# Two-layer transformer trunk with four gated attention branches and an MLP

A Trainium2 kernel in raw Bass, and a series of changes to it. Each change is traced through the code, then its result is given.

Every compute engine runs a hardware loop over `DEPTH` layers, and semaphores whose counts keep growing from layer to layer order the engines. Weight chunks arrive in `raw`; the scalar engine rounds each into `w_hi`, the vector engine stores the remainder in `w_lo`, and `split_product` forms high-high, high-low and low-high matmuls. For each gate the tensor engine fills a bank of `bank_w`, the scalar engine writes a tanh into a slot of `big`, and the vector engine's `branch` multiplies the branch output by one plus that value and sums into `mix`. The factor 0.5 that turns one plus tanh into a sigmoid is applied when `mix` is split into `act_hi` and `act_lo` for the output projection. The MLP squares a ReLU and splits the square in the same way, with two alternating buffers.

## The inputs

The reference program's inputs, by name, type and shape:

~~~text
x: float32 [1, 256, 1024]
norm1_g: float32 [2, 1024]
w_in: float32 [2, 1024, 2144]
w_gate: float32 [2, 1024, 4096]
b_gate: float32 [2, 4096]
a_q_norm_g: float32 [2, 64]
a_k_norm_g: float32 [2, 64]
b_rel_bias: float32 [2, 4, 15, 31]
c_sink: float32 [2, 4]
d_q_norm_g: float32 [2, 192]
d_kv_norm_g: float32 [2, 128]
d_w_uq: float32 [2, 192, 384]
d_w_ukv: float32 [2, 128, 512]
w_branch: float32 [2, 4, 256, 1024]
w_o: float32 [2, 1024, 1024]
norm2_g: float32 [2, 1024]
w_ff1: float32 [2, 1024, 4096]
w_ff2: float32 [2, 4096, 1024]
final_g: float32 [1024]
~~~

## The kernel

This version passes the check below. Parts that the changes do not touch are left out, as marked.

~~~python
from contextlib import ExitStack
import numpy as np
import concourse.bass as bass
from concourse import mybir
F32 = mybir.dt.float32
F32R = mybir.dt.float32r
ALU = mybir.AluOpType
ACT = mybir.ActivationFunctionType
AX = mybir.AxisListType.X
P = 128
D = 1024
SEQ = 256
T = SEQ // P
KD = D // P
DEPTH = 2
GRID_W = 64
ROWS = SEQ // GRID_W
HD = 64
H = 4
NB = 4
NA_ROWS, NA_COLS = 8, 16
BIAS_ROW = 2 * NA_COLS - 1
WINDOW = 128
QR, KVR, ROPE = 192, 128, 32
DQ = HD + ROPE
D_FF = 4 * D
EPS = 1e-6
MASKED = -1e30
AQ, AK, AV, BQ, BK, BV, CQ, CK, CV, DCQ, DCKV, DKR, IN_W = np.cumsum(
    [0, 256, 128, 128, 256, 256, 256, 256, 128, 128, QR, KVR, ROPE]).tolist()
IN_N = 8
IN_C = IN_W // IN_N
GATE_N = 4 * NB
Y_AFTER = {4 * n + 6: n for n in range(NB - 1)}
FF_N = D_FF // 256
CHUNKS = [("in", j) for j in range(IN_N)]
for _i in range(GATE_N):
    CHUNKS.append(("gate", _i))
    if _i in Y_AFTER:
        CHUNKS.append(("y", Y_AFTER[_i]))
# ... lines 41 to 44 left out
NC = len(CHUNKS)
POS = {name: c for c, name in enumerate(CHUNKS)}
RAW, RING = 2, 4
AHEAD = 2
WMAX = KD * IN_C
assert NC % RING == 0 and NC % RAW == 0
W_JOBS = []
for _i in range(GATE_N):
    W_JOBS.append(("gate", _i, 0))
    if _i in Y_AFTER:
        W_JOBS += [("y", Y_AFTER[_i], q) for q in range(4)]
W_JOBS += [("y", NB - 1, q) for q in range(4)]
W_AT = {job: k for k, job in enumerate(W_JOBS)}
HEADS = [(n, hh if n % 2 else (hh % 2) * 2 + hh // 2, hh // 2, hh % 2) for n in range(NB) for hh in range(H)]
NH = len(HEADS)
X_AT = {
# ... lines 61 to 64 left out
X_JOBS = list(X_AT)
X_STEP = {at: name for name, at in X_AT.items()}
NX = len(X_JOBS)
G1, G2, BG, GQ, GKV = 0, KD, 2 * KD, 2 * KD + NB * KD, 2 * KD + NB * KD + 2
NCOL = GKV + 1
C_ID = 0
C_RA = C_ID + P
C_RD = C_RA + 2 * T * HD
C_DIST = C_RD + 2 * T * ROPE
C_WIN = C_DIST + T * SEQ
C_FLIP = C_WIN + GRID_W
C_N = C_FLIP + P
DVE_LINKS, POOL_LINKS = 74, 8
def constants():
    tok = np.arange(SEQ)
    def rot(pos, half):
        inv = np.power(np.float32(10000.0), -np.arange(half, dtype=np.float32) / np.float32(half))
        ang = (pos.astype(np.float32)[:, None] * inv).astype(np.float32).astype(np.float64)
        c, s = np.cos(ang).astype(np.float32), np.sin(ang).astype(np.float32)
        return np.concatenate([c, c], 1), np.concatenate([-s, s], 1)
    rc, rs = rot(tok // GRID_W, HD // 4)
    cc, cs = rot(tok % GRID_W, HD // 4)
    dc, ds = rot(tok, ROPE // 2)
    dist = np.abs(tok[:, None] - tok[None, :]).astype(np.float32)
    dist[dist > WINDOW] = -MASKED
    col = np.arange(P) % GRID_W
    first = np.clip(col[::-1] - NA_COLS // 2, 0, GRID_W - NA_COLS)[:, None]
    kc = np.arange(GRID_W)[None, :]
    window = np.where((kc >= first) & (kc < first + NA_COLS), 0.0, MASKED).astype(np.float32)
    def tiles(a):
        return a.reshape(T, P, -1).transpose(1, 0, 2).reshape(P, -1)
    parts = [np.eye(P, dtype=np.float32), tiles(np.concatenate([rc, cc], 1)), tiles(np.concatenate([rs, cs], 1)),
             tiles(dc), tiles(ds), tiles(dist), window, np.eye(P, dtype=np.float32)[::-1] * HD ** 0.5]
    table = np.ascontiguousarray(np.concatenate(parts, 1), dtype=np.float32)
    assert table.shape == (P, C_N)
    return table
def trunk_kernel(nc, x, norm1_g, w_in, w_gate, b_gate, a_q_norm_g, a_k_norm_g, b_rel_bias, c_sink,
# ... lines 102 to 104 left out
    with ctx:
        def sb(name, shape, dt=F32):
            return ctx.enter_context(nc.sbuf_tensor(name, shape, dt))
        def ps(name, shape):
            return ctx.enter_context(nc.psum_tensor(name, shape, F32))
        def sem(name):
            return ctx.enter_context(nc.semaphore(name))
        raw = sb("raw", [P, RAW, WMAX])
        w_hi = sb("w_hi", [P, RING, WMAX], F32R)
        w_lo = sb("w_lo", [P, RING, WMAX], F32R)
        xs = sb("xs", [P, T, D])
        act_hi = sb("act_hi", [P, KD, SEQ], F32R)
        act_lo = sb("act_lo", [P, KD, SEQ], F32R)
        qkv = sb("qkv", [P, T, IN_W])
        big = sb("big", [P, 8, 512])
        h = big[:, 0:4, :].rearrange("p a b -> p (a b)").rearrange("p (t d) -> p t d", t=T)
        relu = [big[:, 4 + b, :] for b in range(2)]
        sq = [big[:, 6 + b, :] for b in range(2)]
        bias = sb("bias", [P, H, T * SEQ])
        bias_flat = bias[:, :, :].rearrange("p a b -> p (a b)")
        qd = bias_flat[:, 0:T * H * DQ].rearrange("p (t h d) -> p t h d", t=T, h=H)
        kd = bias_flat[:, T * H * DQ:2 * T * H * DQ].rearrange("p (t h d) -> p t h d", t=T, h=H)
        part_hi = sb("part_hi", [P, 2, 2, SEQ], F32R)
        part_lo = sb("part_lo", [P, 2, 2, SEQ], F32R)
        qk_ab = sb("qk_ab", [P, 8, SEQ])
        qk_c = sb("qk_c", [P, 3, SEQ])
        qT = {0: qk_ab[:, 0:2, :], 1: qk_ab[:, 3:5, :], 2: qk_c[:, 0:2, :], 3: qk_ab[:, 0:4, :]}
        kT = {0: qk_ab[:, 2:3, :], 1: qk_ab[:, 5:7, :], 2: qk_c[:, 2:3, :], 3: qk_ab[:, 4:8, :]}
        prob = sb("prob", [P, 2, T, SEQ])
        probT = sb("probT", [P, 2, T, SEQ])
        mix = sb("mix", [P, 4, 512])
        scratch = mix[:, :, :].rearrange("p a b -> p (a b)")
        tmp = sb("tmp", [P, 512])
        vd = sb("vd", [P, T, H, HD])
        cq_order = vd[:, :, :, :].rearrange("p t h d -> p t (h d)")
# ... lines 140 to 144 left out
        vec_all = sb("vec_all", [P, DEPTH * NCOL])
        vec = sb("vec", [P, NCOL])
        gain_qk = sb("gain_qk", [P, 2, HD])
        sink = sb("sink", [P, H])
# ... lines 149 to 185 left out
        rows_landed = sem("rows_landed")
        rows_clear = sem("rows_clear")
        rows_turned = sem("rows_turned")
        half_ready = sem("half_ready")
# ... lines 190 to 203 left out
        bias_ready = sem("bias_ready")
        nsink_ready = sem("nsink_ready")
        ss_a_ready = sem("ss_a_ready")
        rs_a_ready = sem("rs_a_ready")
        ss_d_ready = sem("ss_d_ready")
        rs_d_ready = sem("rs_d_ready")
        a_ready = sem("a_ready")
        lat_ready = sem("lat_ready")
        cq_ready = sem("cq_ready")
        d_ready = sem("d_ready")
        x_turned = sem("x_turned")
        x_evac = sem("x_evac")
        gate_tanh = sem("gate_tanh")
        scored = sem("scored")
        top_ready = sem("top_ready")
        exp_ready = sem("exp_ready")
        prob_ready = sem("prob_ready")
        prob_turned = sem("prob_turned")
        probT_ready = sem("probT_ready")
        pv_done = sem("pv_done")
        o_hi_ready = sem("o_hi_ready")
        o_lo_ready = sem("o_lo_ready")
        y_done = sem("y_done")
        y_read = sem("y_read")
        mix_ready = sem("mix_ready")
        mix_hi_ready = sem("mix_hi_ready")
        mix_lo_ready = sem("mix_lo_ready")
        acc_done = sem("acc_done")
        relu_ready = sem("relu_ready")
# ... lines 233 to 238 left out
        def f32(ap):
            return ap.bitcast(F32)
        def chunk_cols(c):
            return WMAX if CHUNKS[c][0] == "in" else 2048
        def split_view(buf, c):
            return buf[:, c % RING, 0:chunk_cols(c)]
        def k_view(buf, c, k):
            return split_view(buf, c).rearrange("p (k n) -> p k n", k=k)
        def lo_count(l, c):
            return l * NC + (c + 1 + RAW)
        def used_count(l, c):
            return l * NC + (c + 1 + RING)
# ... lines 251 to 255 left out
            def one(ap, l):
                return ap[bass.ds(l, 1)]
# ... lines 258 to 286 left out
        def _(pool):
            link = [0]
            def chained(ins, l):
                link[0] += 1
                ins.then_inc(pool_link, 1)
                pool.wait_ge(pool_link, l * POOL_LINKS + (link[0]))
            nc.gpsimd.memset(neg_half[:, :], -0.5)
            nc.gpsimd.memset(neg_one[:, :], -1.0)
# ... lines 295 to 300 left out
            def inverse_root(dst, src, inv_width, l):
                n = src.shape[-1]
                if inv_width is not None:
                    chained(nc.gpsimd.tensor_tensor(src, src, inv_width, ALU.mult), l)
                chained(nc.gpsimd.tensor_tensor(src, src, eps[:, 0:n], ALU.add), l)
                return nc.gpsimd.tensor_tensor(dst, src, neg_half[:, 0:n], ALU.pow)
            def norm(k, l):
                for t in range(T):
                    pool.wait_ge(mean_ready, k * T + (t + 1))
                    inverse_root(rstd[:, t:t + 1], mean[:, t:t + 1], None, l).then_inc(rstd_ready, 1)
            with pool.Fori(0, DEPTH) as l:
                norm(2 * l, l)
# ... lines 313 to 319 left out
                pool.wait_ge(sink_landed, l * 16 + 16)
                nc.gpsimd.tensor_tensor(nsink[:, :], sink[:, :], neg_one[:, :], ALU.mult).then_inc(nsink_ready, 1)
                pool.wait_ge(ss_a_ready, l + 1)
                inverse_root(rs_a[:, :, :].rearrange("p t h -> p (t h)"), ss_a[:, :, :].rearrange("p t h -> p (t h)"),
# ... lines 324 to 337 left out
                nc.gpsimd.tensor_tensor(rows, rows, window.unsqueeze(1).to_broadcast([P, H * T * ROWS, GRID_W]),
                                        ALU.add).then_inc(bias_ready, 1)
                pool.wait_ge(ss_d_ready, l + 1)
                inverse_root(rs_d[:, :, :].rearrange("p t h -> p (t h)"), ss_d[:, :, :].rearrange("p t h -> p (t h)"),
# ... lines 342 to 349 left out
        def _(act):
            act.dma_start(cst[:, :], table).then_inc(cst_landed, 16)
            act.wait_ge(rows_clear, 1)
            for l in range(DEPTH):
                r = l * NCOL
# ... lines 355 to 358 left out
            def split_hi(c, l):
                if c >= NC:
                    return
                act.wait_ge(landed[c % RAW], l * (NC // RAW * 32) + (c // RAW + 1) * 32)
                act.wait_ge(w_used, l * NC + (c + 1))
                nc.scalar.activation(split_view(w_hi, c), raw[:, c % RAW, 0:chunk_cols(c)],
                                     ACT.Copy).then_inc(w_hi_ready, 1)
            def square_sum(k):
                for t in range(T):
                    act.wait_ge(x_ready, k * T + (t + 1))
                    nc.scalar.activation(h[:, t, :], xs[:, t, :], ACT.Square, scale=float(D) ** -0.5,
                                         accum_out=mean[:, t:t + 1]).then_inc(mean_ready, 1)
            def turned_hi(k, gain):
                for kc in range(KD):
                    act.wait_ge(h_turned, k * 4 + (kc // 2 + 1))
                    src = turn_banks[kc // 2][:, (kc % 2) * SEQ:(kc % 2 + 1) * SEQ]
                    nc.scalar.activation(act_hi[:, kc, :], src, ACT.Copy,
                                         scale=vec[:, gain + kc:gain + kc + 1]).then_inc(h_hi_ready, 1)
            def evac(step, l):
                name = X_STEP.get(step)
# ... lines 379 to 397 left out
                elif name in ("ukv0", "ukv1"):
                    t = int(name[-1])
                    kv = bank_x[:, :].rearrange("p (h m d) -> p h m d", h=H, m=2)
                    nc.scalar.activation(kd[:, t, :, 0:HD], kv[:, :, 0, :], ACT.Copy)
                    ins = nc.scalar.activation(vd[:, t, :, :], kv[:, :, 1, :], ACT.Copy)
                else:
                    to = (qT if name[1] == "q" else kT)[3]
                    b = int(name[-1])
                    ins = nc.scalar.activation(to[0:DQ, 2 * b:2 * b + 2, :], x2[0:DQ, :, :], ACT.Copy)
                ins.then_inc(x_evac, 1)
            def exps(i, l):
# ... lines 409 to 413 left out
                if n == 2:
                    act.wait_ge(sink_landed, l * 16 + 16)
                    nc.scalar.activation(esink[:, b, :], ntop[:, b, :], ACT.Exp, bias=sink[:, hd:hd + 1])
                scale = (DQ if n == 3 else HD) ** -0.5
                for t in range(T):
                    ins = nc.scalar.activation(prob[:, b, t, :], bank_acc[:, b, t * SEQ:(t + 1) * SEQ], ACT.Exp,
                                               bias=ntop[:, b, t:t + 1], scale=scale, accum_out=psum_p[:, b, t:t + 1])
                ins.then_inc(exp_ready, 1)
            def probT_evac(i, l):
                b = i % 2
                act.wait_ge(prob_turned, l * NH + (i + 1))
                if i >= 2:
                    act.wait_ge(pv_done, l * NH + (i - 1))
                nc.scalar.activation(probT[:, b, :, :].rearrange("p t s -> p (t s)"), bank_acc[:, 2 + b, :],
                                     ACT.Copy).then_inc(probT_ready, 1)
            def heads_hi(i, l):
                n, _, blk, half = HEADS[i]
                if half == 0:
                    return
                act.wait_ge(pv_done, l * NH + (i + 1))
                if n >= 2:
                    act.wait_ge(w_used, used_count(l, POS["y", n - 2]))
                nc.scalar.activation(part_hi[:, n % 2, blk, :], bank_o[:, blk * SEQ:(blk + 1) * SEQ],
                                     ACT.Copy).then_inc(o_hi_ready, 1)
            def gate(i, l):
                act.wait_ge(w_used, used_count(l, POS["gate", i]))
                if i >= 8:
                    act.wait_ge(y_read, l * 16 + (i - 7))
                bank = bank_w[:, W_AT["gate", i, 0] % 2, :]
                for d in range(2):
                    ins = nc.scalar.activation(big[:, i % 8, d * SEQ:(d + 1) * SEQ], bank[:, d * SEQ:(d + 1) * SEQ],
                                               ACT.Tanh, bias=vec[:, BG + 2 * i + d:BG + 2 * i + d + 1], scale=0.5)
                ins.then_inc(gate_tanh, 1)
            def mlp(i, l, k):
                b = k % 2
                act.wait_ge(w_used, l * NC + (i * 2 + (POS["f1", 1] - 1 + RING)) if k > 0 else used_count(l, POS["f1", 0]))
                nc.scalar.activation(relu[b], bank_w[:, b, :], ACT.Relu).then_inc(relu_ready, 1)
                act.wait_ge(relu_ready, l * FF_N + i + 1)
                nc.scalar.activation(part_hi[:, b, :, :].rearrange("p k s -> p (k s)"), relu[b],
                                     ACT.Square).then_inc(u_hi_ready, 1)
            with act.Fori(0, DEPTH) as l:
                split_hi(0, l)
                square_sum(2 * l)
                split_hi(1, l)
                turned_hi(2 * l, G1)
                for j in range(IN_N):
# ... lines 460 to 463 left out
                    nc.scalar.activation(qkv[:, 0, j * IN_C:(j + 1) * IN_C], bank_w[:, 0, 0:IN_C],
                                         ACT.Copy).then_inc(in_act, 1)
                evac((-1, 0), l)
                for i in range(NH + 3):
# ... lines 468 to 472 left out
                    if i >= 3:
                        heads_hi(i - 3, l)
                    if i < GATE_N:
                        split_hi(POS["gate", i] + AHEAD, l)
                        gate(i, l)
                    evac((i, 1), l)
                    if i in Y_AFTER:
                        split_hi(POS["y", Y_AFTER[i]] + AHEAD, l)
                split_hi(POS["y", NB - 1] + AHEAD, l)
                for q in range(4):
                    act.wait_ge(mix_ready, l * 4 + (q + 1))
                    nc.scalar.activation(act_hi[:, 2 * q:2 * q + 2, :].rearrange("p k s -> p (k s)"), mix[:, q, :],
                                         ACT.Copy, scale=0.5).then_inc(mix_hi_ready, 1)
                for c in range(2):
                    split_hi(POS["o", c] + AHEAD, l)
                split_hi(POS["o", 2] + AHEAD, l)
                split_hi(POS["o", 3] + AHEAD, l)
                square_sum(2 * l + 1)
                turned_hi(2 * l + 1, G2)
                for i in range(FF_N):
                    split_hi(POS["f1", i] + AHEAD, l)
                    mlp(i, l, i)
                    if i:
                        split_hi(POS["f2", i - 1] + AHEAD, l)
            square_sum(2 * DEPTH)
        @block.vector
        def _(dve):
            link = [0]
            def chained(ins, l):
                link[0] += 1
                ins.then_inc(dve_link, 1)
                dve.wait_ge(dve_link, l * DVE_LINKS + link[0])
            nc.vector.memset(vec_rows[:, :], 0.0).then_inc(rows_clear, 1)
            dve.sem_inc(w_lo_ready, RAW)
            for t in range(T):
                dve.wait_ge(x_landed, 16 * T)
                dve.sem_inc(x_ready, 1)
            dve.wait_ge(rows_turned, 1)
            nc.vector.tensor_copy(vec_all[:, :], bank_x[:, 0:DEPTH * NCOL]).then_inc(rows_clear, 1)
            dve.wait_ge(rows_clear, 2)
            gate_bias = vec_all[:, :].rearrange("p (l c) -> p l c", l=DEPTH)[:, :, BG:BG + NB * KD]
            nc.vector.tensor_scalar(gate_bias, gate_bias, 0.5, None, ALU.mult).then_inc(rows_clear, 1)
            dve.wait_ge(rows_clear, 3)
            def split_lo(c, l):
                if c >= NC:
                    return
                dve.wait_ge(w_hi_ready, l * NC + (c + 1))
                nc.vector.tensor_tensor(split_view(w_lo, c), raw[:, c % RAW, 0:chunk_cols(c)], f32(split_view(w_hi, c)),
                                        ALU.subtract).then_inc(w_lo_ready, 1)
            def scale_x(k):
                for t in range(T):
                    dve.wait_ge(rstd_ready, k * T + (t + 1))
                    nc.vector.tensor_scalar(h[:, t, :], xs[:, t, :], rstd[:, t:t + 1], None, ALU.mult).then_inc(h_ready, 1)
            def turned_lo(k, gain):
                for kc in range(KD):
                    dve.wait_ge(h_hi_ready, k * KD + (kc // 2 * 2 + 2))
                    src = turn_banks[kc // 2][:, (kc % 2) * SEQ:(kc % 2 + 1) * SEQ]
                    nc.vector.scalar_tensor_tensor(out=act_lo[:, kc, :], in0=src, scalar=vec[:, gain + kc:gain + kc + 1],
                                                   in1=f32(act_hi[:, kc, :]), op0=ALU.mult,
                                                   op1=ALU.subtract).then_inc(h_lo_ready, 1)
            def residual(k, last_chunk, l):
                for t in range(T):
                    if t == 0:
                        dve.wait_ge(acc_done, l * 2 + (k + 1))
                    else:
                        dve.wait_ge(w_used, used_count(l, POS[last_chunk]))
                    for m in range(2):
                        xv = xs[:, t, m * 512:(m + 1) * 512]
                        ins = nc.vector.tensor_tensor(xv, xv, bank_acc[:, 2 * t + m, :], ALU.add)
                    ins.then_inc(x_ready, 1)
            qk_a = scratch[:, 0:T * 384].rearrange("p (t c) -> p t c", t=T)
            rot_a = scratch[:, T * 384:2 * T * 384].rearrange("p (t c) -> p t c", t=T)
            def a_squares(l):
                dve.wait_ge(in_act, l * IN_N + 2)
                dve.wait_ge(in_dve, l * IN_N + 2)
                chained(nc.vector.tensor_tensor(qk_a, qkv[:, :, AQ:AV], qkv[:, :, AQ:AV], ALU.mult), l)
                nc.vector.tensor_reduce(ss_a[:, :, :].rearrange("p t h -> p (t h)"),
                                        qk_a.rearrange("p t (h d) -> p (t h) d", d=HD), AX, ALU.add).then_inc(ss_a_ready, 1)
            def a_norm(l):
                dve.wait_ge(rs_a_ready, l + 1)
                dve.wait_ge(gains_landed, l * 32 + 32)
                dve.wait_ge(in_dve, l * IN_N + 2)
                for t in range(T):
                    src, dst = (v[:, t, :].rearrange("p (h d) -> p h d", d=HD) for v in (qkv[:, :, AQ:AV], qk_a))
                    for a, b, step, to in ((0, 4, 2, 0), (1, 4, 2, 2), (4, 6, 1, 4)):
                        scale = rs_a[:, t, a:b:step]
                        ins = nc.vector.tensor_tensor(dst[:, to:to + 2, :], src[:, a:b:step, :],
                                                      scale.unsqueeze(2).to_broadcast([P, 2, HD]), ALU.mult)
# ... lines 561 to 567 left out
            def a_rotate(l):
# ... lines 569 to 581 left out
                chained(ins, l)
                nc.vector.tensor_tensor(qkv[:, :, AQ:AV], qk_a, rot_a, ALU.add).then_inc(a_ready, 1)
            sq_d = scratch[:, 0:T * (QR + KVR)].rearrange("p (t c) -> p t c", t=T)
            def c_order(l):
                dve.wait_ge(in_act, l * IN_N + IN_N)
                dve.wait_ge(in_dve, l * IN_N + IN_N)
                for t in range(T):
                    ins = nc.vector.tensor_copy(cq_order[:, t].rearrange("p (g u d) -> p g u d", g=2, u=2),
                                                qkv[:, t, CQ:CK].rearrange("p (u g d) -> p g u d", u=2, g=2))
                ins.then_inc(cq_ready, 1)
            def d_squares(l):
                dve.wait_ge(in_act, l * IN_N + IN_N)
                dve.wait_ge(a_ready, l + 1)
                dve.wait_ge(in_dve, l * IN_N + IN_N)
                chained(nc.vector.tensor_tensor(sq_d, qkv[:, :, DCQ:DKR], qkv[:, :, DCQ:DKR], ALU.mult), l)
                nc.vector.tensor_reduce(ss_d[:, :, 0], sq_d[:, :, 0:QR], AX, ALU.add)
                nc.vector.tensor_reduce(ss_d[:, :, 1], sq_d[:, :, QR:QR + KVR], AX, ALU.add).then_inc(ss_d_ready, 1)
            def d_norm(l):
                dve.wait_ge(rs_d_ready, l + 1)
                for t in range(T):
                    for k, (a, b) in enumerate(((DCQ, DCKV), (DCKV, DKR))):
                        v = qkv[:, t, a:b]
                        ins = nc.vector.tensor_scalar(v, v, rs_d[:, t, k:k + 1], None, ALU.mult)
                ins.then_inc(lat_ready, 1)
            def d_rotate(l):
# ... lines 607 to 612 left out
                for s in range(2):
# ... lines 614 to 616 left out
                    nc.vector.tensor_tensor(rk[:, :, a], k[:, :, b], sin_d[:, :, a], ALU.mult)
                ins = nc.vector.tensor_tensor(krot[:, :, :], k, cos_d, ALU.mult)
                chained(ins, l)
                nc.vector.tensor_tensor(q, q, cos_d.unsqueeze(2).to_broadcast([P, T, H, ROPE]), ALU.mult)
                ins = nc.vector.tensor_tensor(krot[:, :, :], krot[:, :, :], rk, ALU.add)
                chained(ins, l)
                chained(nc.vector.tensor_tensor(q, q, rq, ALU.add), l)
                nc.vector.tensor_copy(kd[:, :, :, HD:DQ], krot[:, :, :].unsqueeze(2).to_broadcast([P, T, H, ROPE])).then_inc(d_ready, 1)
            def maxima(i, l):
# ... lines 626 to 628 left out
                dve.wait_ge(scored, l * NH + (i + 1))
                scale = (DQ if n == 3 else HD) ** -0.5
                if n == 2:
                    slope = 2.0 ** (-8.0 * (hd + 1) / H)
                    chained(nc.vector.scalar_tensor_tensor(out=s, in0=dist, scalar=-slope / scale, in1=s,
                                                           op0=ALU.mult, op1=ALU.add), l)
                chained(nc.vector.tensor_reduce(top[:, b, :], s.rearrange("p (t s) -> p t s", t=T), AX, ALU.max), l)
                if n == 2:
                    dve.wait_ge(nsink_ready, l + 1)
                    ins = nc.vector.scalar_tensor_tensor(out=ntop[:, b, :], in0=top[:, b, :], scalar=-scale,
                                                         in1=nsink[:, hd:hd + 1].to_broadcast([P, T]),
                                                         op0=ALU.mult, op1=ALU.min)
                else:
                    ins = nc.vector.tensor_scalar(ntop[:, b, :], top[:, b, :], -scale, None, ALU.mult)
                ins.then_inc(top_ready, 1)
            def normalise(i, l):
                n, _, _, _ = HEADS[i]
                b = i % 2
                dve.wait_ge(exp_ready, l * NH + (i + 1))
                if n == 2:
                    chained(nc.vector.tensor_tensor(psum_p[:, b, :], psum_p[:, b, :], esink[:, b, :], ALU.add), l)
                chained(nc.vector.reciprocal(rsum[:, b, :], psum_p[:, b, :]), l)
                for t in range(T):
                    ins = nc.vector.tensor_scalar(prob[:, b, t, :], prob[:, b, t, :], rsum[:, b, t:t + 1], None, ALU.mult)
                ins.then_inc(prob_ready, 1)
            def heads_lo(i, l):
                n, _, blk, half = HEADS[i]
                if half == 0:
                    return
                dve.wait_ge(o_hi_ready, l * (NH // 2) + (i // 2 + 1))
                nc.vector.tensor_tensor(part_lo[:, n % 2, blk, :], bank_o[:, blk * SEQ:(blk + 1) * SEQ],
                                        f32(part_hi[:, n % 2, blk, :]), ALU.subtract).then_inc(o_lo_ready, 1)
            def branch(n, l):
                dve.wait_ge(gate_tanh, l * GATE_N + (4 * n + 4))
                for q in range(4):
                    if q < 3:
                        dve.wait_ge(y_done, l * 12 + (3 * n + q + 1))
                    else:
                        dve.wait_ge(w_used, used_count(l, POS["y", n]))
                    y = bank_w[:, W_AT["y", n, q] % 2, :]
                    g = big[:, (4 * n + q) % 8, :]
                    if n == 0:
                        nc.vector.scalar_tensor_tensor(out=mix[:, q, :], in0=g, scalar=1.0, in1=y, op0=ALU.add,
                                                       op1=ALU.mult).then_inc(y_read, 1)
                        continue
                    nc.vector.scalar_tensor_tensor(out=tmp[:, :], in0=g, scalar=1.0, in1=y, op0=ALU.add,
                                                   op1=ALU.mult).then_inc(y_read, 1)
                    dve.wait_ge(y_read, l * 16 + (4 * n + q + 1))
                    ins = nc.vector.tensor_tensor(mix[:, q, :], mix[:, q, :], tmp[:, :], ALU.add)
                    if n == NB - 1:
                        ins.then_inc(mix_ready, 1)
                        dve.wait_ge(mix_ready, l * 4 + (q + 1))
                    else:
                        chained(ins, l)
            def mlp(i, l, k):
                b = k % 2
                dve.wait_ge(relu_ready, l * FF_N + i + 1)
                chained(nc.vector.tensor_tensor(sq[b], relu[b], relu[b], ALU.mult), l)
                dve.wait_ge(u_hi_ready, l * FF_N + i + 1)
                nc.vector.tensor_tensor(part_lo[:, b, :, :].rearrange("p k s -> p (k s)"), sq[b],
                                        f32(part_hi[:, b, :, :].rearrange("p k s -> p (k s)")),
                                        ALU.subtract).then_inc(u_lo_ready, 1)
            with dve.Fori(0, DEPTH) as l:
                chained(nc.vector.tensor_copy(vec[:, :], vec_all[:, bass.ds(l * NCOL, NCOL)]), l)
                split_lo(0, l)
                scale_x(2 * l)
                split_lo(1, l)
                turned_lo(2 * l, G1)
                for j in range(IN_N):
                    split_lo(j + AHEAD, l)
                    dve.wait_ge(w_used, used_count(l, j))
                    nc.vector.tensor_copy(qkv[:, 1, j * IN_C:(j + 1) * IN_C], bank_w[:, 1, 0:IN_C]).then_inc(in_dve, 1)
# ... lines 701 to 704 left out
                    if j == 4:
                        a_rotate(l)
                c_order(l)
                for i in range(NH + 3):
                    if 1 <= i <= NH:
                        maxima(i - 1, l)
                    if i < GATE_N:
                        split_lo(POS["gate", i] + AHEAD, l)
                    if i >= 3:
                        heads_lo(i - 3, l)
                    if 1 <= i <= NH:
                        normalise(i - 1, l)
                    if i == 2:
                        d_squares(l)
                    if i == 4:
                        d_norm(l)
                    if i == 10:
                        d_rotate(l)
                    if i in Y_AFTER:
                        split_lo(POS["y", Y_AFTER[i]] + AHEAD, l)
                        branch(Y_AFTER[i], l)
                split_lo(POS["y", NB - 1] + AHEAD, l)
                branch(NB - 1, l)
                for q in range(4):
                    dve.wait_ge(mix_hi_ready, l * 4 + (q + 1))
                    v = act_hi[:, 2 * q:2 * q + 2, :].rearrange("p k s -> p (k s)")
                    nc.vector.scalar_tensor_tensor(out=act_lo[:, 2 * q:2 * q + 2, :].rearrange("p k s -> p (k s)"),
                                                   in0=mix[:, q, :], scalar=0.5, in1=f32(v), op0=ALU.mult,
                                                   op1=ALU.subtract).then_inc(mix_lo_ready, 1)
                for c in range(4):
                    split_lo(POS["o", c] + AHEAD, l)
                residual(0, ("o", 3), l)
                scale_x(2 * l + 1)
                turned_lo(2 * l + 1, G2)
                for i in range(FF_N):
                    split_lo(POS["f1", i] + AHEAD, l)
                    mlp(i, l, i)
                    if i:
                        split_lo(POS["f2", i - 1] + AHEAD, l)
                residual(1, ("f2", FF_N - 1), l)
                used = link[0]
            assert used == DVE_LINKS, used
            dve.wait_ge(final_g_landed, 16)
            for t in range(T):
                dve.wait_ge(rstd_ready, 2 * T * DEPTH + t + 1)
                nc.vector.scalar_tensor_tensor(out=h[:, t, :], in0=xs[:, t, :], scalar=rstd[:, t:t + 1],
                                               in1=scratch[:, 0:D], op0=ALU.mult, op1=ALU.mult).then_inc(h_ready, 1)
        @block.tensor
        def _(pe):
# ... lines 754 to 758 left out
            def split_product(dst, sides, start, stop):
                for k, (s_hi, s_lo, m_hi, m_lo) in enumerate(sides):
                    first, last = start and k == 0, stop and k == len(sides) - 1
                    nc.tensor.matmul(dst, s_hi, m_hi, start=first, stop=False)
                    nc.tensor.matmul(dst, s_hi, m_lo, start=False, stop=False)
                    ins = nc.tensor.matmul(dst, s_lo, m_hi, start=False, stop=last)
                return ins
            def turn_h(k):
                for t in range(T):
                    pe.wait_ge(h_ready, k * T + (t + 1))
                    for kc in range(KD):
                        at = (kc % 2) * SEQ + t * P
                        ins = nc.tensor.transpose(turn_banks[kc // 2][:, at:at + P], h[:, t, kc * P:(kc + 1) * P], ident)
                        if t == T - 1 and kc % 2 == 1:
                            ins.then_inc(h_turned, 1)
            def small(step, l):
                name = X_STEP.get(step)
                if name is None:
                    return
                k = X_JOBS.index(name)
# ... lines 779 to 821 left out
            def scores(i, l):
# ... lines 823 to 835 left out
                for t in range(T):
                    keys = slice(t * SEQ, (t + 1) * SEQ)
                    if n == 1:
                        nc.tensor.matmul(bank_acc[:, b, keys], flip, bias[:, hd, keys], start=True, stop=False)
                    ins = nc.tensor.matmul(bank_acc[:, b, keys], q[:, t * P:(t + 1) * P], k, start=(n != 1), stop=True)
                ins.then_inc(scored, 1)
            def turn_prob(i, l):
                b = i % 2
                pe.wait_ge(prob_ready, l * NH + (i + 1))
                if i >= 2:
                    pe.wait_ge(probT_ready, l * NH + (i - 1))
                for kt in range(T):
                    for t in range(T):
                        at = kt * SEQ + t * P
                        ins = nc.tensor.transpose(bank_acc[:, 2 + b, at:at + P], prob[:, b, t, kt * P:(kt + 1) * P], ident)
                ins.then_inc(prob_turned, 1)
# ... lines 852 to 860 left out
                        a = {0: AV + half * HD, 1: BV + hd * HD, 2: CV + half * HD}[n]
                        v = qkv[:, kt, a:a + HD]
                    ins = nc.tensor.matmul(bank_o[half * HD:(half + 1) * HD, blk * SEQ:(blk + 1) * SEQ], v,
                                           probT[:, i % 2, kt, :], start=(kt == 0), stop=(kt == T - 1))
                ins.then_inc(pv_done, 1)
            def bank_free(job, l):
                k = W_AT[job]
                if k < 2:
                    pe.wait_ge((in_act, in_dve)[k], l * IN_N + IN_N)
                    return
                kind, n, q = W_JOBS[k - 2]
                if kind == "gate":
                    pe.wait_ge(gate_tanh, l * GATE_N + (n + 1))
                else:
                    pe.wait_ge(y_read, l * 16 + (4 * n + q + 1))
            def feature_blocks(bank, c):
                hi, lo = k_view(w_hi, c, KD), k_view(w_lo, c, KD)
                for d in range(2):
                    sides = [(hi[:, kc, d * P:(d + 1) * P], lo[:, kc, d * P:(d + 1) * P], act_hi[:, kc, :], act_lo[:, kc, :])
                             for kc in range(KD)]
                    ins = split_product(bank[:, d * SEQ:(d + 1) * SEQ], sides, True, True)
                ins.then_inc(w_used, 1)
            def gate(i, l):
                bank_free(("gate", i, 0), l)
                pe.wait_ge(w_lo_ready, lo_count(l, POS["gate", i]))
                feature_blocks(bank_w[:, W_AT["gate", i, 0] % 2, :], POS["gate", i])
            def branch(n, l):
                c = POS["y", n]
                pe.wait_ge(w_lo_ready, lo_count(l, c))
                pe.wait_ge(o_lo_ready, l * (NH // 2) + (2 * n + 2))
                hi, lo = k_view(w_hi, c, 2), k_view(w_lo, c, 2)
                for q in range(4):
                    bank_free(("y", n, q), l)
                    for d in range(2):
                        f = slice((2 * q + d) * P, (2 * q + d + 1) * P)
                        sides = [(hi[:, k, f], lo[:, k, f], part_hi[:, n % 2, k, :], part_lo[:, n % 2, k, :]) for k in range(2)]
                        ins = split_product(bank_w[:, W_AT["y", n, q] % 2, d * SEQ:(d + 1) * SEQ], sides, True, True)
                    ins.then_inc(y_done if q < 3 else w_used, 1)
            def token_sum(c, a_hi, a_lo, t, start, stop):
                hi, lo = k_view(w_hi, c, 2), k_view(w_lo, c, 2)
                tok = slice(t * P, (t + 1) * P)
                for m in range(2):
                    sides = [(a_hi[:, k, tok], a_lo[:, k, tok], hi[:, k, m * 512:(m + 1) * 512], lo[:, k, m * 512:(m + 1) * 512])
                             for k in range(2)]
                    ins = split_product(bank_acc[:, 2 * t + m, :], sides, start, stop)
                return ins
            def mlp_in(i, l, k):
                b = k % 2
                if k >= 2:
                    pe.wait_ge(relu_ready, l * FF_N + i - 1)
                c = POS["f1", k]
                pe.wait_ge(w_lo_ready, lo_count(l, c))
                feature_blocks(bank_w[:, b, :], c)
            def mlp_out(i, l, k):
                c = POS["f2", k]
                pe.wait_ge(w_lo_ready, lo_count(l, c))
                pe.wait_ge(u_lo_ready, l * FF_N + i + 1)
                for t in range(T):
                    ins = token_sum(c, part_hi[:, k % 2], part_lo[:, k % 2], t, k == 0, k == FF_N - 1)
                    if k == FF_N - 1 and t == 0:
                        ins.then_inc(acc_done, 1)
                ins.then_inc(w_used, 1)
            with pe.Fori(0, DEPTH) as l:
# ... lines 924 to 952 left out
                for c in range(4):
                    pe.wait_ge(mix_lo_ready, l * 4 + (c + 1))
                    pe.wait_ge(w_lo_ready, lo_count(l, POS["o", c]))
                    ins = token_sum(POS["o", c], act_hi[:, 2 * c:2 * c + 2], act_lo[:, 2 * c:2 * c + 2], 0, c == 0, c == 3)
# ... lines 957 to 967 left out
_INS = ["x", "norm1_g", "w_in", "w_gate", "b_gate", "a_q_norm_g", "a_k_norm_g", "b_rel_bias", "c_sink", "d_q_norm_g",
        "d_kv_norm_g", "d_w_uq", "d_w_ukv", "w_branch", "w_o", "norm2_g", "w_ff1", "w_ff2", "final_g"]
def kernel(**inputs):
    import concourse.bacc as bacc
    from concourse.bass_utils import run_bass_kernel_spmd
    nc = bacc.Bacc("TRN2", target_bir_lowering=False, num_devices=1)
    arrays = {f"in_{n}": np.ascontiguousarray(inputs[n]) for n in _INS}
    arrays["in_table"] = constants()
    args = [nc.dram_tensor(n, a.shape, mybir.dt.from_np(a.dtype), kind="ExternalInput").ap() for n, a in arrays.items()]
    args.append(nc.dram_tensor("out_y", (1, SEQ, D), F32, kind="ExternalOutput").ap())
    trunk_kernel(nc, *args)
    r = run_bass_kernel_spmd(nc, [arrays], core_ids=[0])
    return r.results[0]["out_y"]
~~~

## The check

Each version is built for the chip and then run in the instruction-level simulator with its race detector on. The run must end, and the outputs must be finite and agree with the reference within bounds. A version can fail by a data race (a PSUM bank conflict among them), a semaphore race, a deadlock, NaN or inf, wrong values, a read of memory that it has not written, or a refusal by the build. The simulator fills memory that was never written with NaN and refuses most reads of bytes that still belong to an earlier tile.

## Change 1, to the kernel above

~~~diff
--- before.py
+++ after.py
@@ -668,11 +668,9 @@
                     y = bank_w[:, W_AT["y", n, q] % 2, :]
                     g = big[:, (4 * n + q) % 8, :]
                     if n == 0:
-                        nc.vector.scalar_tensor_tensor(out=mix[:, q, :], in0=g, scalar=1.0, in1=y, op0=ALU.add,
-                                                       op1=ALU.mult).then_inc(y_read, 1)
+                        nc.vector.tensor_tensor(mix[:, q, :], y, g, ALU.mult).then_inc(y_read, 1)
                         continue
-                    nc.vector.scalar_tensor_tensor(out=tmp[:, :], in0=g, scalar=1.0, in1=y, op0=ALU.add,
-                                                   op1=ALU.mult).then_inc(y_read, 1)
+                    nc.vector.tensor_tensor(tmp[:, :], y, g, ALU.mult).then_inc(y_read, 1)
                     dve.wait_ge(y_read, l * 16 + (4 * n + q + 1))
                     ins = nc.vector.tensor_tensor(mix[:, q, :], mix[:, q, :], tmp[:, :], ALU.add)
                     if n == NB - 1:
~~~

The change replaces the fused add-one-and-multiply in the vector engine's `branch` with a plain product of `y` and `g`, for the first branch and the later ones. Two things are to be checked: whether the product of `y` and the value left in `big` is the gated branch at the scale the later 0.5 expects, and whether `y_read` still follows the last read of that `bank_w` bank and `big` slot.

The scalar engine's `gate` applies `ACT.Tanh` with `scale=0.5` and a bias that setup has halved, so a slot of `big` holds t = tanh((z + b) / 2), between -1 and 1. The sigmoid of z + b is 0.5 (1 + t). The 0.5 comes later: the copy into `act_hi` has `scale=0.5` and the subtraction into `act_lo` has `scalar=0.5`. So `mix` has to hold the sum of (1 + t) y over the branches. The new product `nc.vector.tensor_tensor(mix[:, q, :], y, g, ALU.mult)` and the one into `tmp` give t y. Each of the four branches falls short by 0.5 y after the split, and where t is negative the contribution has the opposite sign.

The product still reads both `y` and `g` and still raises `y_read`. `bank_free` waits for l * 16 + (4 * n + q + 1), and gate i from 8 on waits for l * 16 + (i - 7), which is product i - 8, the last reader of slot i % 8. The order holds; the values are wrong.

Verdict: it gives wrong values.

Result: the version gave wrong values.

~~~text
output 0 (1, 256, 1024): relative error 1.195e+00 (under 2e-2 is asked for); farthest at (0, 126, 796): 2.2567014694213867 for -3.0832560062408447
~~~

## Change 2, to the kernel above

~~~diff
--- before.py
+++ after.py
@@ -511,7 +511,7 @@
             nc.vector.tensor_copy(vec_all[:, :], bank_x[:, 0:DEPTH * NCOL]).then_inc(rows_clear, 1)
             dve.wait_ge(rows_clear, 2)
             gate_bias = vec_all[:, :].rearrange("p (l c) -> p l c", l=DEPTH)[:, :, BG:BG + NB * KD]
-            nc.vector.tensor_scalar(gate_bias, gate_bias, 0.5, None, ALU.mult).then_inc(rows_clear, 1)
+            nc.vector.tensor_scalar(gate_bias, gate_bias, -1.0, None, ALU.mult).then_inc(rows_clear, 1)
             dve.wait_ge(rows_clear, 3)
             def split_lo(c, l):
                 if c >= NC:
~~~

The change multiplies the gate biases in `vec_all` by -1.0 instead of 0.5 during setup. Two things are to be checked: whether the third `rows_clear` increment still orders the in-place write of `gate_bias` before the copy into `vec`, and whether the bias that `ACT.Tanh` takes from `vec` matches the `scale=0.5` applied to the gate's product.

`rows_clear` gets three increments: from the `memset` of `vec_rows`, from the copy into `vec_all`, and from the in-place `tensor_scalar` on `gate_bias`. The vector engine waits for 2 before the in-place write and for 3 after it. The copy from `vec_all` into `vec` opens the layer loop, behind the wait for 3. The constant alters none of these counts, so `vec` receives finished biases.

The scalar engine computes func(scale * in + bias). With `scale=0.5` the tanh argument is 0.5 z plus the column of `vec`. `branch` adds 1 and the split into `act_hi` and `act_lo` halves, which gives 0.5 (1 + tanh(u)), the sigmoid of 2u. A gate of z + b needs u = 0.5 z + 0.5 b, so the column must be half the bias.

The column is now -b. Then u = 0.5 z - b and the gate is the sigmoid of z - 2b, off by 3b in its argument. `gate_bias` covers `NB * KD` = 32 columns in each layer, so all sixteen gates carry the error into `mix`.

Verdict: it gives wrong values.

Result: the version gave wrong values.

~~~text
output 0 (1, 256, 1024): relative error 8.706e-01 (under 2e-2 is asked for); farthest at (0, 211, 750): -2.599529981613159 for 1.6052665710449219
~~~

## Change 3, to the kernel above

~~~diff
--- before.py
+++ after.py
@@ -677,7 +677,6 @@
                     ins = nc.vector.tensor_tensor(mix[:, q, :], mix[:, q, :], tmp[:, :], ALU.add)
                     if n == NB - 1:
                         ins.then_inc(mix_ready, 1)
-                        dve.wait_ge(mix_ready, l * 4 + (q + 1))
                     else:
                         chained(ins, l)
             def mlp(i, l, k):
~~~

The change removes the vector engine's own wait on `mix_ready` after each add into `mix` in the last branch. Two things are to be checked: whether each add has finished reading `tmp` before the next `scalar_tensor_tensor` overwrites it, and whether the write of `mix[:, q, :]` is complete before the vector engine reads it to form `act_lo`.

In branch 3 each turn q writes `tmp`, waits for `y_read` at l * 16 + (4 * n + q + 1), and adds `tmp` into `mix[:, q, :]`. That wait covers the product, which raises `y_read`. The add raises `mix_ready`, and the vector engine no longer waits for it. Take q = 0 and q = 1. The product of q = 1 waits only for `y_done` at l * 12 + 11. The tensor engine raises that after `bank_free`, and two jobs before `("y", 3, 1)` stands gate 15, so its wait there is on `gate_tanh`. This path does not pass through the add. The Trainium skill's page "VectorE: DVE Perf Modes" calls the gap between two Vector instructions no data-visibility fence. The product of q = 1 therefore writes `tmp` with the add's read of it unordered: a data race.

The write of `mix[:, q, :]` is ordered through the scalar engine. It waits for `mix_ready` at l * 4 + (q + 1), copies, and raises `mix_hi_ready`, which the vector engine awaits before forming `act_lo`. That place holds.

Verdict: it fails with a data race.

Result: the version failed with a data race.

~~~text
RaceCondition: Single-core race (core 0)
WRITE(tmp) without proper synchronization with prior op READ(tmp) which is DVE instruction #207, but this WRITE is only synchronized with DVE instructions through #206.
Prior Instruction I-2513 : DVE TensorTensor wait:S[y_read]>=R[DVE_tmp_2382] out=[dt.float32@mix_set:[[2048, 128], [1, 512]]] in=[dt.float32@mix_set:[[2048, 128], [1, 512]], dt.float32@tmp_set:[[512, 128], [1, 512]]] op=AluOpType.add  update:S[mix_ready]++1
[cut]
~~~

## Change 4, to the kernel above

~~~diff
--- before.py
+++ after.py
@@ -74,7 +74,7 @@
 C_WIN = C_DIST + T * SEQ
 C_FLIP = C_WIN + GRID_W
 C_N = C_FLIP + P
-DVE_LINKS, POOL_LINKS = 74, 8
+DVE_LINKS, POOL_LINKS = 90, 8
 def constants():
     tok = np.arange(SEQ)
     def rot(pos, half):
@@ -213,7 +213,8 @@
         d_ready = sem("d_ready")
         x_turned = sem("x_turned")
         x_evac = sem("x_evac")
-        gate_tanh = sem("gate_tanh")
+        gate_exp = sem("gate_exp")
+        gate_ready = sem("gate_ready")
         scored = sem("scored")
         top_ready = sem("top_ready")
         exp_ready = sem("exp_ready")
@@ -442,8 +443,8 @@
                 bank = bank_w[:, W_AT["gate", i, 0] % 2, :]
                 for d in range(2):
                     ins = nc.scalar.activation(big[:, i % 8, d * SEQ:(d + 1) * SEQ], bank[:, d * SEQ:(d + 1) * SEQ],
-                                               ACT.Tanh, bias=vec[:, BG + 2 * i + d:BG + 2 * i + d + 1], scale=0.5)
-                ins.then_inc(gate_tanh, 1)
+                                               ACT.Exp, bias=vec[:, BG + 2 * i + d:BG + 2 * i + d + 1], scale=-1.0)
+                ins.then_inc(gate_exp, 1)
             def mlp(i, l, k):
                 b = k % 2
                 act.wait_ge(w_used, l * NC + (i * 2 + (POS["f1", 1] - 1 + RING)) if k > 0 else used_count(l, POS["f1", 0]))
@@ -511,7 +512,7 @@
             nc.vector.tensor_copy(vec_all[:, :], bank_x[:, 0:DEPTH * NCOL]).then_inc(rows_clear, 1)
             dve.wait_ge(rows_clear, 2)
             gate_bias = vec_all[:, :].rearrange("p (l c) -> p l c", l=DEPTH)[:, :, BG:BG + NB * KD]
-            nc.vector.tensor_scalar(gate_bias, gate_bias, 0.5, None, ALU.mult).then_inc(rows_clear, 1)
+            nc.vector.tensor_scalar(gate_bias, gate_bias, -1.0, None, ALU.mult).then_inc(rows_clear, 1)
             dve.wait_ge(rows_clear, 3)
             def split_lo(c, l):
                 if c >= NC:
@@ -658,21 +659,25 @@
                 dve.wait_ge(o_hi_ready, l * (NH // 2) + (i // 2 + 1))
                 nc.vector.tensor_tensor(part_lo[:, n % 2, blk, :], bank_o[:, blk * SEQ:(blk + 1) * SEQ],
                                         f32(part_hi[:, n % 2, blk, :]), ALU.subtract).then_inc(o_lo_ready, 1)
+            def gate(i, l):
+                dve.wait_ge(gate_exp, l * GATE_N + (i + 1))
+                g = big[:, i % 8, :]
+                chained(nc.vector.tensor_scalar(g, g, 1.0, None, ALU.add), l)
+                nc.vector.reciprocal(g, g).then_inc(gate_ready, 1)
             def branch(n, l):
-                dve.wait_ge(gate_tanh, l * GATE_N + (4 * n + 4))
                 for q in range(4):
                     if q < 3:
                         dve.wait_ge(y_done, l * 12 + (3 * n + q + 1))
                     else:
                         dve.wait_ge(w_used, used_count(l, POS["y", n]))
+                    if q == 0:
+                        dve.wait_ge(gate_ready, l * GATE_N + (4 * n + 4))
                     y = bank_w[:, W_AT["y", n, q] % 2, :]
                     g = big[:, (4 * n + q) % 8, :]
                     if n == 0:
-                        nc.vector.scalar_tensor_tensor(out=mix[:, q, :], in0=g, scalar=1.0, in1=y, op0=ALU.add,
-                                                       op1=ALU.mult).then_inc(y_read, 1)
+                        nc.vector.tensor_tensor(mix[:, q, :], y, g, ALU.mult).then_inc(y_read, 1)
                         continue
-                    nc.vector.scalar_tensor_tensor(out=tmp[:, :], in0=g, scalar=1.0, in1=y, op0=ALU.add,
-                                                   op1=ALU.mult).then_inc(y_read, 1)
+                    nc.vector.tensor_tensor(tmp[:, :], y, g, ALU.mult).then_inc(y_read, 1)
                     dve.wait_ge(y_read, l * 16 + (4 * n + q + 1))
                     ins = nc.vector.tensor_tensor(mix[:, q, :], mix[:, q, :], tmp[:, :], ALU.add)
                     if n == NB - 1:
@@ -714,6 +719,8 @@
                         heads_lo(i - 3, l)
                     if 1 <= i <= NH:
                         normalise(i - 1, l)
+                    if 1 <= i <= GATE_N:
+                        gate(i - 1, l)
                     if i == 2:
                         d_squares(l)
                     if i == 4:
@@ -728,9 +735,8 @@
                 for q in range(4):
                     dve.wait_ge(mix_hi_ready, l * 4 + (q + 1))
                     v = act_hi[:, 2 * q:2 * q + 2, :].rearrange("p k s -> p (k s)")
-                    nc.vector.scalar_tensor_tensor(out=act_lo[:, 2 * q:2 * q + 2, :].rearrange("p k s -> p (k s)"),
-                                                   in0=mix[:, q, :], scalar=0.5, in1=f32(v), op0=ALU.mult,
-                                                   op1=ALU.subtract).then_inc(mix_lo_ready, 1)
+                    nc.vector.tensor_tensor(act_lo[:, 2 * q:2 * q + 2, :].rearrange("p k s -> p (k s)"), mix[:, q, :],
+                                            f32(v), ALU.subtract).then_inc(mix_lo_ready, 1)
                 for c in range(4):
                     split_lo(POS["o", c] + AHEAD, l)
                 residual(0, ("o", 3), l)
@@ -870,7 +876,7 @@
                     return
                 kind, n, q = W_JOBS[k - 2]
                 if kind == "gate":
-                    pe.wait_ge(gate_tanh, l * GATE_N + (n + 1))
+                    pe.wait_ge(gate_exp, l * GATE_N + (n + 1))
                 else:
                     pe.wait_ge(y_read, l * 16 + (4 * n + q + 1))
             def feature_blocks(bank, c):
~~~

The change computes the gate as the reciprocal of one plus an exponential, adds a vector-engine `gate` step with new semaphores, and rewrites the branch products and the `act_lo` subtraction. Two things are to be checked: whether `DVE_LINKS` equals the chained links of one layer with the sixteen gates included, and whether `act_hi` is the rounded value of `mix` whose small remainder `act_lo` holds.

The new vector-engine `gate` calls `chained` once, around the add of 1.0. The loop runs i from 0 to 18 and calls `gate(i - 1, l)` for i from 1 to `GATE_N`, sixteen times. The rewritten products and the `act_lo` subtraction raise `y_read` and `mix_lo_ready`, not links. A layer has 74 + 16 = 90 links, so the assertion and the offset `l * DVE_LINKS` agree. `ACT.Exp` with `scale=-1.0` and a negated bias gives exp(-(z + b)); add and reciprocal turn it into the sigmoid, and `branch` waits for `gate_ready` at 4 * n + 4. `mix` therefore needs no factor.

`act_hi` is still copied with `scale=0.5`, so it is half of `mix`, and `act_lo` is `mix` minus that half, no small remainder. Their sum is still `mix`, up to the rounding of `act_lo`. `split_product` omits only low times low, here half of `mix` times the weight's rounding remainder. Even with a rounding as coarse as one part in 256, each loss is at most about 0.2 % of its term, a tenth of the 2e-2 that the messages of changes 1 and 2 ask for. The values stay within bounds.

Verdict: it passes the check.

Result: the version passed the check.

## Change 5, on top of change 4

~~~diff
--- before.py
+++ after.py
@@ -483,7 +483,7 @@
                 for q in range(4):
                     act.wait_ge(mix_ready, l * 4 + (q + 1))
                     nc.scalar.activation(act_hi[:, 2 * q:2 * q + 2, :].rearrange("p k s -> p (k s)"), mix[:, q, :],
-                                         ACT.Copy, scale=0.5).then_inc(mix_hi_ready, 1)
+                                         ACT.Copy).then_inc(mix_hi_ready, 1)
                 for c in range(2):
                     split_hi(POS["o", c] + AHEAD, l)
                 split_hi(POS["o", 2] + AHEAD, l)
~~~

The change drops `scale=0.5` from the scalar engine's copy of `mix` into `act_hi`. Two things are to be checked: whether `act_hi` and `act_lo` are the rounded part and the remainder of one and the same value, and whether every gate in `big` has passed its reciprocal, as counted by `gate_ready`, before `branch` multiplies by it.

The scalar engine waits for `mix_ready` at l * 4 + (q + 1) and copies `mix[:, q, :]` into the F32R tile `act_hi`, now at factor 1. The vector engine waits for `mix_hi_ready` at l * 4 + (q + 1) and writes `mix[:, q, :]` minus `f32(v)`, where `v` is that same slice of `act_hi`. Both start from the same 512 columns at the same scale, so `act_lo` is the rounding remainder and the two sum to `mix`. The slots of `big` hold the reciprocal of 1 + exp(-(z + b)), the whole sigmoid, so no 0.5 is owed.

`gate(i - 1, l)` is issued in turns 1 to 16, and each reciprocal raises `gate_ready` once. The Trainium skill's page "PSUM — Partial Sum Buffer" states that the Vector queue is strict FIFO, so the count follows gate order. `branch(n, l)` waits at q = 0 for l * 16 + (4 * n + 4), ahead of its four products on gates 4n to 4n + 3. Branches 0, 1 and 2 stand in turns 6, 10 and 14, after 6, 10 and 14 gates, where 4, 8 and 12 are needed. Branch 3 follows all sixteen.

Verdict: it passes the check.

Result: the version passed the check.

## Change 6, on top of change 5

~~~diff
--- before.py
+++ after.py
@@ -675,9 +675,11 @@
                     y = bank_w[:, W_AT["y", n, q] % 2, :]
                     g = big[:, (4 * n + q) % 8, :]
                     if n == 0:
-                        nc.vector.tensor_tensor(mix[:, q, :], y, g, ALU.mult).then_inc(y_read, 1)
+                        nc.vector.scalar_tensor_tensor(out=mix[:, q, :], in0=g, scalar=1.0, in1=y, op0=ALU.add,
+                                                       op1=ALU.mult).then_inc(y_read, 1)
                         continue
-                    nc.vector.tensor_tensor(tmp[:, :], y, g, ALU.mult).then_inc(y_read, 1)
+                    nc.vector.scalar_tensor_tensor(out=tmp[:, :], in0=g, scalar=1.0, in1=y, op0=ALU.add,
+                                                   op1=ALU.mult).then_inc(y_read, 1)
                     dve.wait_ge(y_read, l * 16 + (4 * n + q + 1))
                     ins = nc.vector.tensor_tensor(mix[:, q, :], mix[:, q, :], tmp[:, :], ALU.add)
                     if n == NB - 1:
~~~

The change makes `branch` on the vector engine add one to the value in `big` before multiplying it by `y`, in both the first-branch and later-branch paths. Two things are to be checked: whether the factor applied to `y` equals the sigmoid gate given what `gate` leaves in `big`, and whether `y_read` still follows the last read of the `bank_w` bank and the `big` slot.

The vector engine's `gate` adds 1.0 in place to exp(-(z + b)) and then writes the reciprocal in place. Once `gate_ready` counts it, a slot of `big` holds s, the sigmoid itself, between 0 and 1. `branch` now takes `in0=g`, `scalar=1.0`, `op0=ALU.add` and `op1=ALU.mult` with `in1=y`, which gives (1 + s) y. In the version it starts from, `act_hi` is a plain copy of `mix` and `act_lo` is `mix` minus `act_hi`, so no factor follows. The projection needs the sum of s y. Each of the four branches brings one whole extra y, and the applied factor lies between 1 and 2 where it must lie between 0 and 1. A closed gate passes its branch in full.

The rewritten instruction reads `y` and `g` and raises `y_read` as it completes. `bank_free` waits for l * 16 + (4 * n + q + 1) before a bank is refilled, and the scalar engine's gate i from 8 on waits for l * 16 + (i - 7), product i - 8 on the same slot. That place holds; the values are wrong.

Verdict: it gives wrong values.

Result: the version gave wrong values.

~~~text
output 0 (1, 256, 1024): relative error 8.137e-01 (under 2e-2 is asked for); farthest at (0, 61, 294): -2.11466121673584 for 2.221531391143799
~~~

## Change 7, on top of change 5

~~~diff
--- before.py
+++ after.py
@@ -119,7 +119,7 @@
         big = sb("big", [P, 8, 512])
         h = big[:, 0:4, :].rearrange("p a b -> p (a b)").rearrange("p (t d) -> p t d", t=T)
         relu = [big[:, 4 + b, :] for b in range(2)]
-        sq = [big[:, 6 + b, :] for b in range(2)]
+        sq = big[:, 6, :]
         bias = sb("bias", [P, H, T * SEQ])
         bias_flat = bias[:, :, :].rearrange("p a b -> p (a b)")
         qd = bias_flat[:, 0:T * H * DQ].rearrange("p (t h d) -> p t h d", t=T, h=H)
@@ -688,9 +688,9 @@
             def mlp(i, l, k):
                 b = k % 2
                 dve.wait_ge(relu_ready, l * FF_N + i + 1)
-                chained(nc.vector.tensor_tensor(sq[b], relu[b], relu[b], ALU.mult), l)
+                chained(nc.vector.tensor_tensor(sq, relu[b], relu[b], ALU.mult), l)
                 dve.wait_ge(u_hi_ready, l * FF_N + i + 1)
-                nc.vector.tensor_tensor(part_lo[:, b, :, :].rearrange("p k s -> p (k s)"), sq[b],
+                nc.vector.tensor_tensor(part_lo[:, b, :, :].rearrange("p k s -> p (k s)"), sq,
                                         f32(part_hi[:, b, :, :].rearrange("p k s -> p (k s)")),
                                         ALU.subtract).then_inc(u_lo_ready, 1)
             with dve.Fori(0, DEPTH) as l:
~~~

The change replaces the two alternating `sq` buffers of the vector engine's `mlp` with the single slot `big[:, 6, :]`. Two things are to be checked: whether the subtraction into `part_lo` has finished reading `sq` before the next call's square overwrites it, and whether `big[:, 6, :]` is disjoint from `h`, `relu` and any gate still to be read while `mlp` runs.

Call i of `mlp` writes `sq` with a chained square, and its subtraction then reads `sq` into `part_lo`. The link covers the square; the subtraction raises only `u_lo_ready`, which the tensor engine's `mlp_out` awaits. Between calls 0 and 1 the vector engine waits for `w_hi_ready` in `split_lo(POS["f1", 1] + AHEAD, l)` and for the layer's second `relu_ready`. That `w_hi` chunk needs the chunk `RING` = 4 places back used, two before `("f1", 1)`. Relu 1 needs `w_used` at the count of `("f1", 1)`. The `split_hi` calls take `("f1", 1)` ahead of `("f2", 0)`, so the count excludes `("f2", 0)`, the chunk whose `mlp_out` follows `u_lo_ready`. Neither wait lies behind subtraction 0. Both calls use `big[:, 6, :]`, so the square of call 1 writes it with that read unordered: a data race.

`h` occupies slots 0 to 3 and `relu` slots 4 and 5. Slot 6 last held gate 14, whose product in branch 3 raised a `y_read` that the vector engine awaited. That place holds.

Verdict: it fails with a data race.

Result: the version failed with a data race.

~~~text
RaceCondition: Single-core race (core 0)
WRITE(big) without proper synchronization with prior op READ(big) which is DVE instruction #270, but this WRITE is only synchronized with DVE instructions through #269.
Prior Instruction I-2720 : DVE TensorTensor wait:S[u_hi_ready]>=R[DVE_tmp_2009] out=[dt.float32r@part_lo_set:[[1024, 128], [1, 512]]] in=[dt.float32@big_set+3072:[[4096, 128], [1, 512]], dt.float32@part_hi_set:[[1024, 128], [1, 512]]] op=AluOpType.subtract  update:S[u_lo_ready]++1
Current Instruction I-2724 : DVE TensorTensor wait:S[relu_ready]>=R[DVE_tmp_2032] out=[dt.float32@big_set+3072:[[4096, 128], [1, 512]]] in=[dt.float32@big_set+2560:[[4096, 128], [1, 512]], dt.float32@big_set+2560:[[4096, 128], [1, 512]]] op=AluOpType.mult  update:S[dve_link]++1
~~~

## Change 8, to the kernel above

~~~diff
--- before.py
+++ after.py
@@ -482,7 +482,7 @@
                 for q in range(4):
                     act.wait_ge(mix_ready, l * 4 + (q + 1))
                     nc.scalar.activation(act_hi[:, 2 * q:2 * q + 2, :].rearrange("p k s -> p (k s)"), mix[:, q, :],
-                                         ACT.Copy, scale=0.5).then_inc(mix_hi_ready, 1)
+                                         ACT.Copy).then_inc(mix_hi_ready, 1)
                 for c in range(2):
                     split_hi(POS["o", c] + AHEAD, l)
                 split_hi(POS["o", 2] + AHEAD, l)
@@ -511,7 +511,7 @@
             nc.vector.tensor_copy(vec_all[:, :], bank_x[:, 0:DEPTH * NCOL]).then_inc(rows_clear, 1)
             dve.wait_ge(rows_clear, 2)
             gate_bias = vec_all[:, :].rearrange("p (l c) -> p l c", l=DEPTH)[:, :, BG:BG + NB * KD]
-            nc.vector.tensor_scalar(gate_bias, gate_bias, 0.5, None, ALU.mult).then_inc(rows_clear, 1)
+            nc.vector.tensor_scalar(gate_bias, gate_bias, -1.0, None, ALU.mult).then_inc(rows_clear, 1)
             dve.wait_ge(rows_clear, 3)
             def split_lo(c, l):
                 if c >= NC:
~~~

The change drops `scale=0.5` from the copy of `mix` into `act_hi` and multiplies the gate biases by -1.0 instead of 0.5. Two things are to be checked: whether `act_hi` and `act_lo` add up to the value the output projection needs with `act_lo` as the rounding remainder, and whether the bias in `vec` suits `ACT.Tanh` with `scale=0.5`.

`mix` holds the sum of (1 + t) y, with t the tanh, so the projection needs 0.5 `mix`. `act_hi` is now the rounded `mix`. `act_lo` is still `scalar=0.5` times `mix` minus `act_hi`, which is about -0.5 `mix`. The two add up to 0.5 `mix`, the value needed. `act_lo` is no longer a small remainder, but `split_product` loses by that only its rounding and its product with `w_lo`, both of rounding size. This place gives the right sum.

The scalar engine computes func(scale * in + bias), so `ACT.Tanh` with `scale=0.5` gets 0.5 z plus a column of `vec`. Since 0.5 (1 + tanh(u)) is the sigmoid of 2u, a gate of z + b needs u = 0.5 z + 0.5 b. Setup now writes -b into `gate_bias`, so u is 0.5 z - b and the gate is the sigmoid of z - 2b, off by 3b. All `NB * KD` = 32 bias columns of each layer are affected, and the product with `y` carries the error into `mix`. The values are wrong.

Verdict: it gives wrong values.

Result: the version gave wrong values.

~~~text
output 0 (1, 256, 1024): relative error 8.706e-01 (under 2e-2 is asked for); farthest at (0, 211, 750): -2.6004295349121094 for 1.6052665710449219
~~~
